# A change to a kernel

A Trainium2 kernel in raw Bass. Each change is traced through the code before it is run; then its result is given, and at the end why.

## The inputs

From the reference program:

~~~python
D_MODEL = 2048
BATCH = 1
SEQ = 256
DEPTH = 1
EPS = 1e-6
HALF_STEP = 0.5
MIX_WIDTH = D_MODEL
A_WIDTH = MIX_WIDTH // 2
A_HEAD_DIM = 128
A_HEADS = A_WIDTH // A_HEAD_DIM
A_CHUNK = 128
B_WIDTH = MIX_WIDTH - A_WIDTH
B_HEAD_DIM = 64
B_HEADS = B_WIDTH // B_HEAD_DIM
B_GROUPS = 2
B_STATE = 128
B_CONV = 4
B_CHUNK = 256
B_CONV_DIM = B_WIDTH + 2 * B_GROUPS * B_STATE
DT_MIN = 0.001
DT_MAX = 0.1
IN_PROJ_DIM = 2 * A_WIDTH + B_WIDTH + B_CONV_DIM + B_HEADS
D_FF = 5504
kernel_name = 'hybrid_gmlp_ssd_macaron_block'
~~~

The reference program's inputs, by name, type and shape:

~~~text
x: float32 [1, 256, 2048]
ffn1_norm_pre: float32 [1, 2048]
ffn1_norm_post: float32 [1, 2048]
ffn1_w_gate: float32 [1, 2048, 5504]
ffn1_w_up: float32 [1, 2048, 5504]
ffn1_w_down: float32 [1, 5504, 2048]
mix_norm_pre: float32 [1, 2048]
mix_norm_post: float32 [1, 2048]
w_in: float32 [1, 2048, 4624]
sgu_norm: float32 [1, 1024]
w_spatial: float32 [1, 8, 128, 128]
b_spatial: float32 [1, 8, 128]
conv_w: float32 [1, 4, 1536]
conv_b: float32 [1, 1536]
dt_bias: float32 [1, 16]
a_log: float32 [1, 16]
d_skip: float32 [1, 16]
ssm_norm: float32 [1, 1024]
w_out: float32 [1, 2048, 2048]
ffn2_norm_pre: float32 [1, 2048]
ffn2_norm_post: float32 [1, 2048]
ffn2_w_gate: float32 [1, 2048, 5504]
ffn2_w_up: float32 [1, 2048, 5504]
ffn2_w_down: float32 [1, 5504, 2048]
~~~

## The kernel

This version passes the check below. Parts that the changes do not touch are left out, as marked.

~~~python
import concourse.bass as bass
from concourse import mybir
from contextlib import ExitStack
F32 = mybir.dt.float32
F32R = mybir.dt.float32r
ACT = mybir.ActivationFunctionType
ALU = mybir.AluOpType
P = 128
EPS = 1e-6
RAW_SLOTS = 4
CHUNK = 16
def hybrid_block(nc, x_in, f1_pre, f1_post, f1_gate, f1_up, f1_down, mix_pre, mix_post, w_in,
                 sgu_norm, w_spatial, b_spatial, conv_w, conv_b, dt_bias, a_log, d_skip, ssm_norm,
                 w_out, f2_pre, f2_post, f2_gate, f2_up, f2_down, out):
    T, D = x_in.shape[1], x_in.shape[2]
    TT = T // P
    KD = D // P
    KF = f1_gate.shape[2] // P
    A_HEADS = w_spatial.shape[1]
    A_WIDTH = A_HEADS * P
    SSM_HEADS = dt_bias.shape[1]
    PAIRS = SSM_HEADS // 2
    B_WIDTH = PAIRS * P
    CONV_TILES = conv_b.shape[1] // P
    TAPS = conv_w.shape[1]
    PAD = TAPS - 1
    GROUPS = (CONV_TILES - PAIRS) // 2
    GROUP_PAIRS = PAIRS // GROUPS
    COL_U, COL_V, COL_Z = 0, A_WIDTH, 2 * A_WIDTH
    COL_CONV = COL_Z + B_WIDTH
    DT_ROW = P - SSM_HEADS
    COL_DT_WINDOW = w_in.shape[2] - P
    assert (T, D, TT, KD, A_HEADS, PAIRS, CONV_TILES, GROUPS) == (256, 2048, 2, 16, 8, 8, 12, 2)
    DOWN = [KF // 4 + (1 if c < KF % 4 else 0) for c in range(4)]
    DOWN_AT = [sum(DOWN[:c]) for c in range(4)]
    W_TILES = 1 + CONV_TILES + A_HEADS + PAIRS + A_HEADS
# ... lines 37 to 41 left out
    CHUNKS = n
    def blocks_of(n):
        for name in ("down1", "down2"):
            if 0 <= n - first[name][0] < 4 * KD:
                return DOWN[(n - first[name][0]) % 4]
        return CHUNK
    PROJ = [("dt", 0, COL_DT_WINDOW)]
# ... lines 49 to 52 left out
    AT = {(kind, index): i for i, (kind, index, _) in enumerate(PROJ)}
    JOBS = {i: [] for i in range(W_TILES)}
# ... lines 55 to 61 left out
    V_NORM_AT = AT["v", A_HEADS - 1] + 2
# ... lines 63 to 70 left out
    SCORES_AT = AT["conv", CONV_TILES - 1] + 2
# ... lines 72 to 77 left out
        diag_at = 8 + 3 * (q // 2) + q % 2
        JOBS[diag_at] += [("diag", q)]
        JOBS[diag_at + 2] += [("decay", q)]
        if q % 2 == 1:
            JOBS[diag_at + 3] += [("decay_exp", q // 2)]
        JOBS[SCORES_AT + 2 + q] += [("masked", q)]
        JOBS[SCORES_AT + 4 + q] += [("mix", q)]
    JOB_ORDER = [job for i in range(W_TILES) for job in JOBS[i]]
    TURNS = [j for j in JOB_ORDER if j[0] in ("dt_rows", "spatial_w", "x_rows", "v_rows")]
    SUMS = [j for j in JOB_ORDER if j[0] in ("decay_sum", "scores", "v_norm", "group_norm")]
    PARAM_ROWS = [("f1_pre", f1_pre), ("f1_post", f1_post), ("mix_pre", mix_pre), ("mix_post", mix_post),
                  ("f2_pre", f2_pre), ("f2_post", f2_post), ("sgu", sgu_norm), ("ssm", ssm_norm),
                  ("conv_b", conv_b)]
    col, column = 0, {}
    for name, vector in PARAM_ROWS:
        column[name] = col
        col += vector.shape[1] // P
    FIRST_ROWS = col
    column["conv_w"] = col
    PARAMS = col + TAPS * CONV_TILES
    assert FIRST_ROWS <= P and TAPS * CONV_TILES <= P
    ctx = ExitStack()
    with ctx:
        at = [(nc.sbuf_base + 31) // 32 * 32]
        def place(name, shape, dtype=F32, offset=None):
            size = 4
            for s in shape[1:]:
                size *= s
            if offset is None:
                offset = at[0]
                at[0] += (size + 31) // 32 * 32
            return nc.alloc_sbuf_tensor_at(name, shape, dtype, offset=offset)
        raw = place("raw", [P, RAW_SLOTS, CHUNK, P])
        high = place("high", [P, 2, CHUNK, P], F32R)
        low = place("low", [P, 2, CHUNK, P], F32R)
        x = place("x", [P, KD, T])
        xg = place("xg", [P, KD, 2 * T], F32R)
        y_at = at[0]
        y = place("y", [P, KD, T])
        low_half = place("low_half", [P, 2, T])
        gate_up = place("gate_up", [P, 2, T])
        total = place("total", [P, T])
        pre_scale = place("pre_scale", [P, T])
        ident = place("ident", [P, P])
        root_table_scratch = place("root_table_scratch", [P, 1])
        ones = place("ones", [P, P])
        params = place("params", [P, PARAMS])
        h_at = at[0]
        h = place("h", [P, KF, 2 * T], F32R)
        h_end = at[0]
        square_sum = gate_up[:, 0, :]
        squares = gate_up[:, 1, :]
        at[0] = h_at
        mixed = place("mixed", [P, KD, 2 * T], F32R)
        mixed_end = at[0]
        TILE = 2 * T * 4
        at[0] = h_at
        token_inverse = place("token_inverse", [P, TT])
        token_scale = place("token_scale", [P, TT])
        scale_diag = place("scale_diag", [P, TT, P])
        at[0] = h_at + 6 * TILE
        x_squares = place("x_squares", [P, KD, T])
        w_rows = place("w_rows", [P, A_HEADS, P])
        assert at[0] <= mixed_end
        decay_group = [place("decay_group0", [P, GROUP_PAIRS, 2, T + P], offset=h_at + 8 * TILE),
                       place("decay_group1", [P, GROUP_PAIRS, 2, T + P], offset=h_at)]
        at[0] = mixed_end
        causal = place("causal", [P, P])
        x_rows = place("x_rows", [P, TT, B_WIDTH])
        w_cols = place("w_cols", [P, A_HEADS, P])
        b_rows = place("b_rows", [P, A_HEADS, P])
        scores = place("scores", [P, GROUPS, T + P])
        diag = place("diag", [P, 2, 2, TT, P])
        conv_in = place("conv_in", [P, 2, T + 8])
        conv = place("conv", [P, T])
        b_state = place("b_state", [P, GROUPS, T])
        c_state = place("c_state", [P, GROUPS, T])
        proj = place("proj", [P, 2, T])
        z_gate = place("z_gate", [P, 2, T])
        v_act = place("v_act", [P, 2, T])
        v_square = place("v_square", [P, T])
        v_gain = place("v_gain", [P, 2, T])
        u_act = place("u_act", [P, 2, T])
        v_sum = place("v_sum", [P, T])
        y_square = place("y_square", [P, T])
        y_sum = place("y_sum", [P, GROUPS, T])
        group_var = place("group_var", [P, T])
        group_scale = place("group_scale", [P, T])
        gate = place("gate", [P, 2, T])
        gated = place("gated", [P, T])
        HT = [P, SSM_HEADS, TT]
# ... lines 169 to 172 left out
            place(name, HT) for name in ("dt_raw", "dt_abs", "dt_exp", "dt_one", "dt_log", "dt_den",
                                         "dt_zero", "dt", "dt_a", "decay_sum"))
        v_var = place("v_var", [P, TT])
        v_scale = place("v_scale", [P, TT])
        assert at[0] <= h_end, (at[0], h_end)
        x_conv = place("x_conv", [P, PAIRS, T], offset=y_at)
        v_rows = place("v_rows", [P, TT, A_WIDTH], offset=y_at + 4 * PAIRS * T)
        at[0] = mixed_end
        x_nat = place("x_nat", [P, TT, D])
        out_nat = place("out_nat", [P, TT, D])
        params_nat = place("params_nat", [P, 2, P])
        assert at[0] <= h_end
        def psum(name, shape):
            return ctx.enter_context(nc.psum_tensor(name, shape, F32))
        acc = [psum("acc0", [P, 2, 512]), psum("acc1", [P, 2, 512])]
        bank_turn = psum("bank_turn", [P, 512])
        bank_decay = psum("bank_decay", [P, 512])
        bank_mix = psum("bank_mix", [P, 512])
        bank_sum = psum("bank_sum", [P, 512])
        bank_spread = bank_mix
        bank_gate = bank_decay
        end_banks = [bank_turn, bank_decay, bank_mix, bank_sum]
        def sem(name):
            return ctx.enter_context(nc.semaphore(name))
        raw_loaded = [sem(f"raw_loaded{s}") for s in range(RAW_SLOTS)]
        high_ready, low_ready, high_used, low_used = (
            sem(s) for s in ("high_ready", "low_ready", "high_used", "low_used"))
        low_half_ready, acc_read = sem("low_half_ready"), sem("acc_read")
        scaled_ready, silu_ready, product_ready, h_high_ready, h_ready = (
            sem(s) for s in ("scaled_ready", "silu_ready", "product_ready", "h_high_ready", "h_ready"))
        squares_ready, square_sum_ready = sem("squares_ready"), sem("square_sum_ready")
        row_sums, variance_ready, inverse_ready, root_ready, diag_made, scale_spread = (
            sem(s) for s in ("row_sums", "variance_ready", "inverse_ready", "root_ready", "diag_made",
                             "scale_spread"))
        pre_scale_ready = sem("pre_scale_ready")
        y_ready, y_scaled, x_ready = sem("y_ready"), sem("y_scaled"), sem("x_ready")
        xg_high_ready, xg_ready = sem("xg_high_ready"), sem("xg_ready")
        x_squares_ready, pool_squares_ready, x_square_sum_ready = (
            sem(s) for s in ("x_squares_ready", "pool_squares_ready", "x_square_sum_ready"))
        x_copied_dve, x_copied_act = sem("x_copied_dve"), sem("x_copied_act")
        x_loaded = [sem(f"x_loaded{q}") for q in range(4)]
        consts_ready, first_params_loaded, params_loaded, params_turned, params_ready = (
            sem(s) for s in ("consts_ready", "first_params_loaded", "params_loaded",
                             "params_turned", "params_ready"))
        root_table = sem("root_table")
        x_turned, out_turned, out_copied, out_copied_act, stored = (
            sem(s) for s in ("x_turned", "out_turned", "out_copied", "out_copied_act", "stored"))
        mixer_loaded, masks_ready, w_masked = sem("mixer_loaded"), sem("masks_ready"), sem("w_masked")
        proj_ready, conv_started, conv_step, conv_act_ready = (
            sem(s) for s in ("proj_ready", "conv_started", "conv_step", "conv_act_ready"))
        turned, turn_read = sem("turned"), sem("turn_read")
        summed, sum_read = sem("summed"), sem("sum_read")
        gate_summed, gate_read, last_u_ready = sem("gate_summed"), sem("gate_read"), sem("last_u_ready")
        dt_step_dve, dt_step_act, dt_ready, da_ready = (
            sem(s) for s in ("dt_step_dve", "dt_step_act", "dt_ready", "da_ready"))
        diag_ready, decay_spread, decay_clamped, decay_exp, decay_ready, x_dt_ready = (
            sem(s) for s in ("diag_ready", "decay_spread", "decay_clamped", "decay_exp", "decay_ready",
                             "x_dt_ready"))
        ssm_out, ssm_read, z_ready, y_gated, y_square_ready, y_sum_ready = (
            sem(s) for s in ("ssm_out", "ssm_read", "z_ready", "y_gated", "y_square_ready", "y_sum_ready"))
        group_step, group_inverse, group_scale_ready, yb_normed, yb_high_ready, yb_ready = (
            sem(s) for s in ("group_step", "group_inverse", "group_scale_ready", "yb_normed",
                             "yb_high_ready", "yb_ready"))
        v_act_ready, v_square_ready, v_gain_ready, v_sum_ready = (
            sem(s) for s in ("v_act_ready", "v_square_ready", "v_gain_ready", "v_sum_ready"))
        v_step, v_inverse, v_scale_ready, v_rows_ready = (
            sem(s) for s in ("v_step", "v_inverse", "v_scale_ready", "v_rows_ready"))
        u_ready, ya_step, ya_raw_ready, ya_high_ready, ya_ready = (
            sem(s) for s in ("u_ready", "ya_step", "ya_raw_ready", "ya_high_ready", "ya_ready"))
        block = ctx.enter_context(nc.Block())
        def at_least(eng, s, value):
            if not (isinstance(value, int) and value <= 0):
                eng.wait_ge(s, value)
        def f32(ap):
            return ap.bitcast(F32)
        def spread(ap, shape, *axes):
            for a in axes:
                ap = ap.unsqueeze(a)
            return ap.to_broadcast(shape)
        def proj_acc(i):
            following = phase("wout")[3]
            return [(1 - following, 0), (following, 1), (following, 0)][(W_TILES - 1 - i) % 3]
        def turn_bank(job):
            spare = acc[1 - phase("wout")[3]][:, 1, :]
            return (bank_turn, spare)[TURNS.index(job) % 2][:, 0:2 * P]
        def param(name, index):
            c = column[name] + index
            return params[:, c:c + 1]
        def phase(name):
            n0, t0 = first[name]
            return n0, n0 % RAW_SLOTS, t0, t0 % 2
        PRE = {"gate1": 0, "proj": 1, "gate2": 2}
        FFNS = [("gate1", "down1", f1_gate, f1_up, f1_down), ("gate2", "down2", f2_gate, f2_up, f2_down)]
        POST = [("down1", "f1_post", 0.25), ("wout", "mix_post", 1.0), ("down2", "f2_post", 0.25)]
        GAIN = ["f1_pre", "mix_pre", "f2_pre"]
        PAIR_ROUNDS = (KF - 2) // 2
        REST = list(range(1 + 2 * PAIR_ROUNDS, KF))
        GROUP = 2
        X_STEPS = ([(0, 1), (1, 2)] + [(k, k + GROUP) for k in range(2, KD - 2, GROUP)]
                   + [(KD - 2, KD - 1), (KD - 1, KD)])
        X_GROUPS = len(X_STEPS)
        IN_GROUPS = KD // GROUP
        def x_tiles(g):
            return slice(*X_STEPS[g])
        def in_tiles(g):
            return slice(GROUP * g, GROUP * (g + 1))
        def steps_within(k):
            return sum(1 for _, end in X_STEPS if end <= k)
        @block.sync
        def _(sp):
            def load(n, s, source, blocks):
                s %= RAW_SLOTS
                at_least(sp, low_ready, n - (RAW_SLOTS - 1))
                sp.dma_start(raw[:, s, 0:blocks, :], source).then_inc(raw_loaded[s], 16)
            def rows(w):
                return w[0].rearrange("(k p) f -> p k f", p=P)
            def gate_up_tile(n, s, gate, up, j):
                load(n, s, rows(gate)[:, :, bass.ds(j * P, P)], KD)
                load(n + 1, s + 1, rows(up)[:, :, bass.ds(j * P, P)], KD)
            def ffn(gate_phase, down_phase, gate, up, down, loaded=0):
                n0, s0, _, _ = phase(gate_phase)
                for j in range(loaded, 3):
                    gate_up_tile(n0 + 2 * j, s0 + 2 * j, gate, up, j)
                with sp.Fori(1, PAIR_ROUNDS) as i:
                    for u in (1, 2):
                        gate_up_tile(i * 4 + (n0 + 2 * u), s0 + 2 * u, gate, up, i * 2 + u)
                for j in REST:
                    gate_up_tile(n0 + 2 * j, s0 + 2 * j, gate, up, j)
                n0, s0, _, _ = phase(down_phase)
                with sp.Fori(0, KD) as d:
                    for c in range(4):
                        load(d * 4 + (n0 + c), s0 + c,
                             rows(down)[:, DOWN_AT[c]:DOWN_AT[c] + DOWN[c], bass.ds(d * P, P)], DOWN[c])
# ... lines 306 to 312 left out
            for name, vector in PARAM_ROWS[1:]:
                c, count = column[name], vector.shape[1] // P
                sp.dma_start(params_nat[c:c + count, 0, :],
                             vector[0].rearrange("(j p) -> j p", p=P)).then_inc(params_loaded, 16)
            sp.dma_start(params_nat[0:TAPS * CONV_TILES, 1, :],
# ... lines 318 to 320 left out
            for i, (_, _, c) in enumerate(PROJ):
                load(n0 + i, s0 + i, rows(w_in)[:, :, c:c + P], KD)
            n0, s0, _, _ = phase("wout")
            with sp.Fori(0, KD // 4) as i:
                for u in range(4):
                    load(i * 4 + (n0 + u), s0 + u, rows(w_out)[:, :, bass.ds(i * (4 * P) + u * P, P)], KD)
            ffn(*FFNS[1])
            out_rows = out[0].rearrange("(t p) d -> p t d", p=P)
            for g in range(4):
                cols = slice(g * 4 * P, (g + 1) * 4 * P)
                sp.wait_ge(out_copied, g + 1)
                sp.dma_start(out_rows[:, 0, cols], out_nat[:, 0, cols]).then_inc(stored, 16)
                sp.wait_ge(out_copied_act, g + 1)
                sp.dma_start(out_rows[:, 1, cols], out_nat[:, 1, cols]).then_inc(stored, 16)
            sp.wait_ge(stored, 8 * 16)
        @block.scalar
        def _(act):
            def split_high(n, s, blocks):
                s %= RAW_SLOTS
                act.wait_ge(raw_loaded[s], n * 4 + (16 - 4 * s))
                at_least(act, high_used, n - 1)
                at_least(act, low_ready, n - 1)
                act.activation(high[:, s % 2, 0:blocks, :], raw[:, s, 0:blocks, :],
                               ACT.Copy).then_inc(high_ready, 1)
            def take_low_half(n_end, t, parity, banks, first_bank=0):
                act.wait_ge(low_used, n_end + 1)
                at_least(act, acc_read, t)
                act.activation(low_half[:, 0:banks, :],
                               acc[parity % 2][:, first_bank:first_bank + banks, T:2 * T],
                               ACT.Copy).then_inc(low_half_ready, 1)
            def hidden_tile(n, s, t, parity, j, f, blocks, norm=None):
                split_high(n + 2, s + 2, blocks[0])
                take_low_half(n + 1, t, parity, 2)
                split_high(n + 3, s + 3, blocks[1])
                if norm is not None:
                    root(2 * norm, 1.0)
                act.wait_ge(scaled_ready, f + 1)
                act.activation(gate_up[:, 0, :], gate_up[:, 0, :], ACT.Silu).then_inc(silu_ready, 1)
                act.wait_ge(product_ready, f + 1)
                act.activation(h[:, bass.ds(j, 1), 0:T], total[:].unsqueeze(1),
                               ACT.Copy).then_inc(h_high_ready, 1)
            def result_tile(n_end, t, parity, d, r, gain, split, norm=None):
                if norm is not None:
                    b, scale = norm
                    act.activation(root_table_scratch[:], ones[:, 0:1], ACT.Sqrt).then_inc(root_table, 1)
                    act.wait_ge(root_table, b + 1)
                    if split is not None:
                        split_high(*split)
                take_low_half(n_end, t, parity, 1)
                if norm is None and split is not None:
                    split_high(*split)
                act.wait_ge(acc_read, t + 1)
                at_least(act, square_sum_ready, r)
                act.activation(squares, total[:], ACT.Square).then_inc(squares_ready, 1)
                if norm is not None:
                    root(2 * b + 1, scale)
                act.activation(y[:, bass.ds(d, 1), :], total[:].unsqueeze(1), ACT.Copy,
                               scale=gain(d)).then_inc(y_ready, 1)
            def root(m, scale):
                act.wait_ge(inverse_ready, m + 1)
                act.activation(token_scale[:], token_inverse[:], ACT.Sqrt, scale=scale).then_inc(root_ready, 1)
            def x_high(p, tiles):
                for k in range(tiles.start, tiles.stop):
                    act.activation(xg[:, k, 0:T], x[:, k, :], ACT.Copy,
                                   scale=param(GAIN[p], k)).then_inc(xg_high_ready, 1)
            def pre_norm(p):
                for g in range(X_GROUPS):
                    act.wait_ge(x_ready, X_GROUPS * (p - 1) + g + 1)
                    x_high(p, x_tiles(g))
                    if g > 0:
                        act.activation(x_squares[:, x_tiles(g - 1), :], x[:, x_tiles(g - 1), :],
                                       ACT.Square).then_inc(x_squares_ready, 1)
            def take_input():
                act.wait_ge(params_ready, 1)
                for g in range(0, IN_GROUPS, 2):
                    act.wait_ge(x_turned, g + 2)
                    act.activation(x[:, in_tiles(g + 1), :],
                                   end_banks[(g + 1) % 4][:].rearrange("p (k t) -> p k t", k=GROUP),
                                   ACT.Copy).then_inc(x_copied_act, 1)
                    act.wait_ge(x_copied_dve, g // 2 + 1)
                    x_high(0, in_tiles(g))
                    act.wait_ge(x_copied_act, g // 2 + 1)
                    x_high(0, in_tiles(g + 1))
                    if g >= IN_GROUPS - 4:
                        c = (g - (IN_GROUPS - 4)) // 2
                        split_high(c, c, CHUNK)
            def ffn(which, gate_phase, down_phase, post_name):
                n0, s0, t0, p0 = phase(gate_phase)
                p = PRE[gate_phase]
                if p == 0:
                    take_input()
                else:
                    pre_norm(p)
                hidden_tile(n0, s0, t0, p0, 0, which * KF, [CHUNK, CHUNK], norm=p)
                with act.Fori(0, PAIR_ROUNDS) as i:
                    for u in (1, 2):
                        hidden_tile(i * 4 + (n0 + 2 * u), s0 + 2 * u, i * 2 + (t0 + u), p0 + u,
                                    i * 2 + u, i * 2 + (which * KF + u), [CHUNK, CHUNK])
                for j in REST:
                    hidden_tile(n0 + 2 * j, s0 + 2 * j, t0 + j, p0 + j, j, which * KF + j,
                                [CHUNK, CHUNK] if j < KF - 1 else DOWN[0:2])
                down(which, down_phase, post_name)
            def down(which, down_phase, post_name):
                n0, s0, t0, p0 = phase(down_phase)
                b = 2 * which
                r0 = b * (KD - 1)
                def tile(n, s, t, parity, d, r, gain, after, norm=None):
                    split_high(n + 2, s + 2, DOWN[2])
                    split_high(n + 3, s + 3, DOWN[3])
                    if after is not None:
                        split_high(n + 4, s + 4, after[0])
                    result_tile(n + 3, t, parity, d, r, gain,
                                None if after is None else (n + 5, s + 5, after[1]), norm)
                def gain_at(d):
                    c = column[post_name]
                    return params[:, bass.ds(d + c, 1)]
                with act.Fori(0, KD // 2 - 1) as i:
                    for u in range(2):
                        tile(i * 8 + (n0 + 4 * u), s0, i * 2 + (t0 + u), p0 + u, i * 2 + u,
                             i * 2 + (r0 + u), gain_at, DOWN[0:2])
                for d in (KD - 2, KD - 1):
                    after = DOWN[0:2] if d < KD - 1 else None if which == 1 else [CHUNK, CHUNK]
                    tile(n0 + 4 * d, s0, t0 + d, p0 + d, d, r0 + d, gain_at, after,
                         (b, POST[b][2]) if d == KD - 1 else None)
            act.dma_start(params_nat[0:KD, 0, :], f1_pre[0].rearrange("(j p) -> j p", p=P)
                          ).then_inc(first_params_loaded, 16)
            ffn(0, "gate1", "down1", "f1_post")
            pre_norm(1)
            n0, s0, t0, p0 = phase("proj")
            act.dma_start(w_rows[:], w_spatial[0].rearrange("h t s -> t h s")).then_inc(mixer_loaded, 16)
            act.dma_start(b_rows[:].rearrange("p h t -> p (h t)"),
                          b_spatial.rearrange("l h t -> l (h t)").to_broadcast([P, A_HEADS * P])
                          ).then_inc(mixer_loaded, 16)
            act.dma_start(dt_bias_rows[:], dt_bias.to_broadcast([P, SSM_HEADS])).then_inc(mixer_loaded, 16)
            act.dma_start(a_rows[:], a_log.to_broadcast([P, SSM_HEADS])).then_inc(mixer_loaded, 16)
            for e in range(2):
                act.dma_start(skip[64 * e:64 * e + 64, :],
                              d_skip[0:1, e:SSM_HEADS:2].to_broadcast([64, PAIRS]),
                              allow_slow_non_contiguous=True).then_inc(mixer_loaded, 16)
            def activate(i):
                kind, k, _ = PROJ[i]
                if kind == "dt":
                    return
                if i < W_TILES - 1:
                    act.wait_ge(proj_ready, i + 1)
                else:
                    act.wait_ge(last_u_ready, 1)
                if kind == "conv":
                    at_least(act, conv_act_ready, k)
                    act.activation(conv[:], conv_in[:, k % 2, 0:T], ACT.Identity,
                                   scale=param("conv_w", k), bias=param("conv_b", k)
                                   ).then_inc(conv_started, 1)
                elif kind == "z":
                    at_least(act, y_gated, k - 1)
                    act.activation(z_gate[:, k % 2, :], proj[:, i % 2, :], ACT.Silu).then_inc(z_ready, 1)
                elif kind == "v":
                    at_least(act, v_square_ready, k - 1)
                    act.activation(v_act[:, k % 2, :], proj[:, i % 2, :], ACT.Gelu).then_inc(v_act_ready, 1)
                    act.wait_ge(v_act_ready, k + 1)
                    if k >= 2:
                        act.wait_ge(turned, TURNS.index(("v_rows", k - 2)) + 1)
                    act.activation(v_gain[:, k % 2, :], v_act[:, k % 2, :], ACT.Copy,
                                   scale=param("sgu", k)).then_inc(v_gain_ready, 1)
                elif kind == "u":
                    at_least(act, ya_raw_ready, k - 1)
                    act.activation(u_act[:, k % 2, :], proj[:, i % 2, :], ACT.Gelu).then_inc(u_ready, 1)
            def conv_silu(c):
                act.wait_ge(conv_step, PAD * (c + 1))
                to = (x_conv[:, c, :] if c < PAIRS else b_state[:, c - PAIRS, :]
                      if c < PAIRS + GROUPS else c_state[:, c - PAIRS - GROUPS, :])
                act.activation(to, conv[:], ACT.Silu).then_inc(conv_act_ready, 1)
            def mixer_job(kind, k):
                if kind == "dt_rows":
# ... lines 494 to 514 left out
                elif kind == "v_root":
                    act.wait_ge(v_inverse, 1)
                    act.activation(v_scale[:], v_var[:], ACT.Sqrt).then_inc(v_scale_ready, 1)
                elif kind == "group_root":
                    act.wait_ge(group_inverse, k + 1)
                    act.activation(group_scale[:], group_var[:], ACT.Sqrt).then_inc(group_scale_ready, 1)
                elif kind == "group_low":
                    act.wait_ge(yb_normed, GROUP_PAIRS * (k + 1))
# ... lines 523 to 541 left out
            def out_tile(n, s, t, parity, d, r, norm=None):
                result_tile(n, t, parity, d, r, lambda d: params[:, bass.ds(d + c, 1)],
                            (n + 2, s + 2, CHUNK), norm)
# ... lines 545 to 557 left out
        def _(dve):
            def split_low(n, s, blocks):
                s %= RAW_SLOTS
                dve.wait_ge(high_ready, n + 1)
                at_least(dve, low_used, n - 1)
                dve.tensor_tensor(low[:, s % 2, 0:blocks, :], raw[:, s, 0:blocks, :],
                                  f32(high[:, s % 2, 0:blocks, :]), ALU.subtract).then_inc(low_ready, 1)
# ... lines 565 to 584 left out
            def result_tile(t, parity, r):
                dve.wait_ge(low_half_ready, t + 1)
                at_least(dve, squares_ready, r)
                dve.tensor_tensor(total[:], acc[parity % 2][:, 0, 0:T], low_half[:, 0, :],
                                  ALU.add).then_inc(acc_read, 1)
            def scale_diagonal(m):
                dve.wait_ge(row_sums, m + 1)
                dve.tensor_scalar(token_inverse[:], bank_sum[:, 0:TT], 1.0 / D, EPS, ALU.mult,
                                  ALU.add).then_inc(variance_ready, 1)
                dve.wait_ge(variance_ready, m + 1)
                dve.reciprocal(token_inverse[:], token_inverse[:]).then_inc(inverse_ready, 1)
                dve.wait_ge(root_ready, m + 1)
                for t in range(TT):
                    last = dve.tensor_scalar(scale_diag[:, t, :], ident[:], token_scale[:, t:t + 1], None,
                                             ALU.mult)
                last.then_inc(diag_made, 1)
            def take_pre_scale(p):
                dve.wait_ge(scale_spread, 2 * p + 1)
                dve.tensor_copy(pre_scale[:], bank_spread[:, 0:T]).then_inc(pre_scale_ready, 1)
                dve.wait_ge(pre_scale_ready, p + 1)
            def scale_y(b, g):
                ys = y[:, x_tiles(g), :]
                dve.tensor_tensor(ys, ys, spread(bank_spread[:, 0:T], [P, ys.shape[1], T], 1),
                                  ALU.mult).then_inc(y_scaled, 1)
            def post_norm(b):
                scale_diagonal(2 * b + 1)
                dve.wait_ge(scale_spread, 2 * b + 2)
                dve.wait_ge(y_ready, KD * (b + 1))
            def x_low(p, tiles):
                for k in range(tiles.start, tiles.stop):
                    dve.wait_ge(xg_high_ready, KD * p + k + 1)
                    dve.scalar_tensor_tensor(xg[:, k, T:2 * T], x[:, k, :], param(GAIN[p], k),
                                             f32(xg[:, k, 0:T]), ALU.mult,
                                             ALU.subtract).then_inc(xg_ready, 1)
# ... lines 619 to 632 left out
            AHEAD = 3
            def update(b):
                post_norm(b)
                for g in range(AHEAD):
                    scale_y(b, g)
                for g in range(X_GROUPS):
                    x_low(b + 1, x_tiles(g))
                    if g + AHEAD < X_GROUPS:
                        scale_y(b, g + AHEAD)
                add_squares(b + 1)
            def ffn(which, gate_phase, down_phase):
                n0, s0, t0, p0 = phase(gate_phase)
                hidden_tile(n0, s0, t0, p0, 0, which * KF, [CHUNK, CHUNK], norm=PRE[gate_phase])
                with dve.Fori(0, PAIR_ROUNDS) as i:
                    for u in (1, 2):
                        hidden_tile(i * 4 + (n0 + 2 * u), s0 + 2 * u, i * 2 + (t0 + u), p0 + u,
                                    i * 2 + u, i * 2 + (which * KF + u), [CHUNK, CHUNK])
                for j in REST:
                    hidden_tile(n0 + 2 * j, s0 + 2 * j, t0 + j, p0 + j, j, which * KF + j,
                                [CHUNK, CHUNK] if j < KF - 1 else DOWN[0:2])
                n0, s0, t0, p0 = phase(down_phase)
                r0 = 2 * which * KD
                def tile(n, s, t, parity, r, after, last=False):
                    split_low(n + 2, s + 2, DOWN[2])
                    split_low(n + 3, s + 3, DOWN[3])
                    if after is not None:
                        split_low(n + 4, s + 4, after[0])
                    result_tile(t, parity, r)
                    if after is not None and not last:
                        split_low(n + 5, s + 5, after[1])
                with dve.Fori(0, KD // 2 - 1) as i:
                    for u in range(2):
                        tile(i * 8 + (n0 + 4 * u), s0, i * 2 + (t0 + u), p0 + u, i * 2 + (r0 + u),
                             DOWN[0:2])
                for d in (KD - 2, KD - 1):
                    after = DOWN[0:2] if d < KD - 1 else None if which == 1 else [CHUNK, CHUNK]
                    tile(n0 + 4 * d, s0, t0 + d, p0 + d, r0 + d, after, d == KD - 1)
# ... lines 670 to 672 left out
            def take_input(g):
                dve.wait_ge(x_turned, g + 1)
                dve.tensor_copy(x[:, in_tiles(g), :],
                                end_banks[g % 4][:].rearrange("p (k t) -> p k t", k=GROUP)
                                ).then_inc(x_copied_dve, 1)
            take_input(0)
            for g in range(IN_GROUPS):
                if g % 2 == 0 and g + 2 < IN_GROUPS:
                    take_input(g + 2)
                dve.wait_ge((x_copied_dve, x_copied_act)[g % 2], g // 2 + 1)
                x_low(0, in_tiles(g))
            split_low(0, 0, CHUNK)
# ... lines 685 to 693 left out
            def conv_taps(c):
                dve.wait_ge(conv_started, c + 1)
                for k in range(1, TAPS):
                    at_least(dve, conv_step, PAD * c + k - 1)
                    dve.scalar_tensor_tensor(conv[:], conv_in[:, c % 2, k:k + T],
                                             param("conv_w", k * CONV_TILES + c), conv[:], ALU.mult,
                                             ALU.add).then_inc(conv_step, 1)
            dt_steps = [0]
            def dt_chain(instruction):
                dt_steps[0] += 1
                instruction.then_inc(dt_step_dve, 1)
                dve.wait_ge(dt_step_dve, dt_steps[0])
# ... lines 706 to 845 left out
        def _(pool):
            pool.memset(ones[:], 1.0).then_inc(consts_ready, 1)
            pool.memset(ident[:], 0.0).then_inc(consts_ready, 1)
            pool.wait_ge(consts_ready, 2)
            pool.affine_select(out=ident[:], in_=ident[:], pattern=[[-1, P]], compare_op=ALU.not_equal,
                               fill=1.0, base=0, channel_multiplier=1).then_inc(consts_ready, 1)
            def sum_squares(b):
                pool.wait_ge(squares_ready, b * KD + 1)
                pool.tensor_copy(square_sum, squares).then_inc(square_sum_ready, 1)
                with pool.Fori(1, KD - 1) as d:
                    pool.wait_ge(squares_ready, d + (b * KD + 1))
                    pool.wait_ge(square_sum_ready, d + b * (KD - 1))
                    pool.tensor_tensor(square_sum, square_sum, squares, ALU.add).then_inc(square_sum_ready, 1)
            def add_residual(b):
                for g in range(X_GROUPS):
                    pool.wait_ge(y_scaled, X_GROUPS * b + g + 1)
                    xs = x[:, x_tiles(g), :]
                    pool.tensor_tensor(xs, xs, y[:, x_tiles(g), :], ALU.add).then_inc(x_ready, 1)
            def squares_of(tiles):
                xs = x[:, tiles, :]
                pool.tensor_tensor(x_squares[:, tiles, :], xs, xs, ALU.mult).then_inc(pool_squares_ready, 1)
            def split_low(n, s):
                s %= RAW_SLOTS
                pool.wait_ge(low_ready, n)
                pool.wait_ge(high_ready, n + 1)
                pool.wait_ge(low_used, n - 1)
                pool.tensor_tensor(low[:, s % 2, :, :], raw[:, s, :, :], f32(high[:, s % 2, :, :]),
                                   ALU.subtract).then_inc(low_ready, 1)
            def last_squares(p):
                pool.wait_ge(x_ready, X_GROUPS * p)
                squares_of(x_tiles(X_GROUPS - 1))
            for g in range(IN_GROUPS):
                pool.wait_ge((x_copied_dve, x_copied_act)[g % 2], g // 2 + 1)
                squares_of(in_tiles(g))
            sum_squares(0)
# ... lines 881 to 910 left out
            def square_v(k):
                pool.wait_ge(v_act_ready, k + 1)
                pool.tensor_tensor(v_square[:], v_act[:, k % 2, :], v_act[:, k % 2, :],
                                   ALU.mult).then_inc(v_square_ready, 1)
                pool.wait_ge(v_square_ready, k + 1)
                if k == 0:
                    pool.tensor_copy(v_sum[:], v_square[:]).then_inc(v_sum_ready, 1)
                else:
                    pool.tensor_tensor(v_sum[:], v_sum[:], v_square[:], ALU.add).then_inc(v_sum_ready, 1)
                pool.wait_ge(v_sum_ready, k + 1)
            ACTIVATED = {"v": v_act_ready, "z": z_ready, "u": u_ready}
# ... lines 922 to 953 left out
            sum_squares(2)
            add_residual(2)
        @block.tensor
        def _(pe):
            def chunk(n, s, blocks, moving, k0, bank, start, stop, order=None, wait_for=None,
                      between=None):
                order = order or list(range(blocks))
                pe.wait_ge(high_ready, n + 1)
                for b in order:
                    if wait_for is not None:
                        wait_for(k0 + b)
                    last = pe.matmul(bank, high[:, s % 2, b, :], moving[:, k0 + b, :],
                                     start=start and b == order[0], stop=False)
                last.then_inc(high_used, 1)
                if between is not None:
                    between()
                pe.wait_ge(low_ready, n + 1)
                for b in order:
                    last = pe.matmul(bank[:, 0:T], low[:, s % 2, b, :], moving[:, k0 + b, 0:T],
                                     start=False, stop=stop and b == order[-1])
                last.then_inc(low_used, 1)
            LAG = 5
            def first_chunks(n, s, p, banks):
                pe.wait_ge(high_ready, n + 1)
                pe.wait_ge(low_ready, n + 1)
                def block(c, k):
                    ends = k == KD - 1
                    product = pe.matmul(banks[c], high[:, (s + c) % 2, k, :], xg[:, k, :],
                                        start=(k == 0), stop=False)
                    if ends:
                        product.then_inc(high_used, 1)
                    product = pe.matmul(banks[c][:, 0:T], low[:, (s + c) % 2, k, :], xg[:, k, 0:T],
                                        start=False, stop=ends)
                    if ends:
                        product.then_inc(low_used, 1)
                for k in range(KD + LAG):
                    if k < KD:
                        pe.wait_ge(xg_ready, KD * p + k + 1)
                        block(0, k)
                    if k == LAG:
                        pe.wait_ge(high_ready, n + 2)
                        pe.wait_ge(low_ready, n + 2)
                    if k >= LAG:
                        block(1, k - LAG)
            def token_sums(sources):
                for t in range(TT):
                    for source in sources:
                        last = pe.matmul(bank_sum[:, t:t + 1], source[:, t * P:(t + 1) * P], ones[:, 0:1],
                                         start=source is sources[0], stop=source is sources[-1])
                last.then_inc(row_sums, 1)
            def spread_scale(m):
                pe.wait_ge(diag_made, m + 1)
                pe.matmul(bank_spread[:, 0:T], ones[:], scale_diag[:].rearrange("p t l -> p (t l)"),
                          start=True, stop=True).then_inc(scale_spread, 1)
            def post_norm(b):
                pe.wait_ge(square_sum_ready, (KD - 1) * (b + 1))
                pe.wait_ge(variance_ready, 2 * b + 1)
                if b == 1:
                    pe.wait_ge(sum_read, len(SUMS))
                pe.wait_ge(squares_ready, KD * (b + 1))
                token_sums([square_sum, squares])
                spread_scale(2 * b + 1)
            def pre_sums(p):
                pe.wait_ge(x_square_sum_ready, 3 * (p + 1))
                at_least(pe, variance_ready, 2 * p)
                token_sums([x_squares[:, k, :] for k in range(4)])
            def hidden_tile(n, s, t, parity, norm=None):
                at_least(pe, acc_read, t - 1)
                bank = acc[parity % 2]
                chunk(n, s, KD, xg, 0, bank[:, 0, :], True, True,
                      between=None if norm is None else lambda: pre_sums(norm))
                if norm is not None:
                    spread_scale(2 * norm)
                chunk(n + 1, s + 1, KD, xg, 0, bank[:, 1, :], True, True)
            def ffn(which, gate_phase, down_phase):
                n0, s0, t0, p0 = phase(gate_phase)
                p = PRE[gate_phase]
                at_least(pe, acc_read, t0 - 1)
                if p == 0:
                    for c in range(2):
                        chunk(n0 + c, s0 + c, KD, xg, 0, acc[p0][:, c, :], True, True,
                              wait_for=lambda k: pe.wait_ge(xg_ready, k + 1))
                        if c == 0:
                            turn_other_params()
                else:
                    first_chunks(n0, s0, p, [acc[p0][:, 0, :], acc[p0][:, 1, :]])
                if p == 0:
                    pe.wait_ge(params_ready, 2)
                hidden_tile(n0 + 2, s0 + 2, t0 + 1, p0 + 1, norm=p)
                hidden_tile(n0 + 4, s0 + 4, t0 + 2, p0 + 2)
                with pe.Fori(1, PAIR_ROUNDS) as i:
                    for u in (1, 2):
                        hidden_tile(i * 4 + (n0 + 2 * u), s0 + 2 * u, i * 2 + (t0 + u), p0 + u)
                for j in REST:
                    hidden_tile(n0 + 2 * j, s0 + 2 * j, t0 + j, p0 + j)
                n0, s0, t0, p0 = phase(down_phase)
                def tile(n, t, parity):
                    at_least(pe, acc_read, t - 1)
                    for c in range(4):
                        pe.wait_ge(h_ready, which * KF + DOWN_AT[c] + DOWN[c])
                        chunk(n + c, s0 + c, DOWN[c], h, DOWN_AT[c], acc[parity % 2][:, 0, :],
                              c == 0, c == 3)
                with pe.Fori(0, KD // 2) as i:
                    for u in range(2):
                        tile(i * 8 + (n0 + 4 * u), i * 2 + (t0 + u), p0 + u)
                post_norm(2 * which)
            params_bank = acc[1][:, 0, :]
            def turn_params(source, rows, c):
                return pe.transpose(params_bank[:, c:c + rows], source[0:rows, :], ident[0:rows, 0:rows])
            def turn_other_params():
                pe.wait_ge(first_params_loaded, 16)
                pe.wait_ge(params_loaded, 16 * len(PARAM_ROWS))
                pe.wait_ge(params_ready, 1)
                turn_params(params_nat[:, 0, :], FIRST_ROWS, 0)
                turn_params(params_nat[:, 1, :], PARAMS - FIRST_ROWS, P).then_inc(params_turned, 1)
            def transpose(to, source):
                return pe.transpose(to, source, ident[:])
            pe.wait_ge(consts_ready, 3)
            pe.wait_ge(first_params_loaded, 16)
            turn_params(params_nat[:, 0, :], KD, 0).then_inc(params_turned, 1)
            for g in range(IN_GROUPS):
                if g % 2 == 0:
                    pe.wait_ge(x_loaded[g // 2], 16)
                if g >= 4:
                    pe.wait_ge((x_copied_dve, x_copied_act)[g % 2], (g - 4) // 2 + 1)
                for k in range(GROUP):
                    for t in range(TT):
# ... lines 1081 to 1084 left out
            def turn_begins(job):
                n = TURNS.index(job)
                at_least(pe, turn_read, n - 1)
                return turn_bank(job)
            def sum_begins(job):
                n = SUMS.index(job)
                if n == 0:
                    pe.wait_ge(variance_ready, 3)
                else:
                    pe.wait_ge(sum_read, n)
            def mixer_job(kind, k):
# ... lines 1096 to 1116 left out
                elif kind == "decay_sum":
# ... lines 1118 to 1120 left out
                    H = SSM_HEADS
                    pe.matmul(bank_sum[:, 0:H], causal[:], dt_a[:, :, 0], start=True, stop=True)
                    pe.matmul(bank_sum[:, H:2 * H], ones[:], dt_a[:, :, 0], start=True, stop=False)
                    pe.matmul(bank_sum[:, H:2 * H], causal[:], dt_a[:, :, 1], start=False,
                              stop=True).then_inc(summed, 1)
                elif kind == "scores":
                    sum_begins(job)
                    pe.wait_ge(conv_act_ready, CONV_TILES)
                    pe.matmul(bank_sum[:, 0:T], b_state[:, k, 0:P], c_state[:, k, :], start=True, stop=True)
                    pe.matmul(bank_sum[:, T:T + P], b_state[:, k, P:T], c_state[:, k, P:T], start=True,
                              stop=True).then_inc(summed, 1)
                elif kind == "decay":
                    pe.wait_ge(diag_ready, k + 1)
                    at_least(pe, decay_clamped, k)
                    pe.matmul(bank_decay[:], ones[:], diag[:, k % 2].rearrange("p e t l -> p (e t l)"),
                              start=True, stop=True).then_inc(decay_spread, 1)
                elif kind == "mix":
                    decay = decay_group[k // GROUP_PAIRS][:, k % GROUP_PAIRS]
# ... lines 1139 to 1141 left out
                    for e in range(2):
                        rows, head = slice(64 * e, 64 * e + 64), slice(k * P + 64 * e, k * P + 64 * e + 64)
                        pe.matmul(bank_mix[rows, 0:T], x_rows[:, 0, head], decay[:, e, 0:T], start=True,
                                  stop=False)
                        last = pe.matmul(bank_mix[rows, P:T], x_rows[:, 1, head], decay[:, e, T:T + P],
                                         start=False, stop=True)
                    last.then_inc(ssm_out, 1)
                elif kind == "v_norm":
                    sum_begins(job)
                    pe.wait_ge(v_sum_ready, A_HEADS)
                    for t in range(TT):
                        last = pe.matmul(bank_sum[:, t:t + 1], v_sum[:, t * P:(t + 1) * P], ones[:, 0:1],
                                         start=True, stop=True)
                    last.then_inc(summed, 1)
                elif kind == "group_norm":
                    sum_begins(job)
                    pe.wait_ge(y_sum_ready, GROUP_PAIRS * (k + 1))
                    pe.matmul(bank_sum[:, 0:T], ones[:], y_sum[:, k, :], start=True,
                              stop=True).then_inc(summed, 1)
                elif kind == "gate_sum":
                    pe.wait_ge(v_rows_ready, TT)
# ... lines 1163 to 1166 left out
                    for c in range(TT):
                        last = pe.matmul(bank_gate[:, c * P:(c + 1) * P], v_rows[:, c, k * P:(k + 1) * P],
                                         w_cols[:, k, :], start=True, stop=True)
                    last.then_inc(gate_summed, 1)
            n0, s0, t0, p0 = phase("proj")
            pe.wait_ge(acc_read, t0)
            def bank_of(i):
                accumulator, bank = proj_acc(i)
                return acc[accumulator][:, bank, :]
            first_chunks(n0, s0, 1, [bank_of(0), bank_of(1)])
            for i in range(W_TILES):
                if i > 1:
                    pe.wait_ge(acc_read, t0 + i - 2)
                    chunk(n0 + i, s0 + i, KD, xg, 0, bank_of(i), True, True,
                          between=(lambda: pre_sums(1)) if i == 2 else None)
                    if i == 2:
# ... lines 1183 to 1187 left out
            def mixed_ready(k):
                if k == order[0]:
                    pe.wait_ge(yb_ready, GROUPS)
                if k == 0:
                    pe.wait_ge(ya_ready, A_HEADS - 1)
                if k == A_HEADS - 1:
                    pe.wait_ge(ya_ready, A_HEADS)
            with pe.Fori(0, KD // 4) as i:
                for u in range(4):
                    at_least(pe, acc_read, i * 4 + (t0 + u - 1))
                    chunk(i * 4 + (n0 + u), s0 + u, KD, mixed, 0, acc[(p0 + u) % 2][:, 0, :], True, True,
                          order=order, wait_for=mixed_ready)
            post_norm(1)
# ... lines 1201 to 1215 left out
_INS = ["x", "ffn1_norm_pre", "ffn1_norm_post", "ffn1_w_gate", "ffn1_w_up", "ffn1_w_down",
# ... lines 1217 to 1219 left out
def kernel(**inputs):
# ... lines 1221 to 1225 left out
    for name in _INS:
        a = np.ascontiguousarray(inputs[name])
        arrays[f"in_{name}"] = a
        args.append(nc.dram_tensor(f"in_{name}", a.shape, mybir.dt.from_np(a.dtype), kind="ExternalInput").ap())
    shape = inputs["x"].shape
    out = nc.dram_tensor("out_x", shape, F32, kind="ExternalOutput").ap()
# ... lines 1232 to 1235 left out
~~~

## The check

Each version is built for the chip and then run in the instruction-level simulator with its race detector on. The run must end, and the outputs must be finite and agree with the reference within bounds. A version can fail by a data race, a semaphore race, a deadlock, NaN or inf, wrong values, a read of memory that it has not written, or a refusal by the build. The simulator fills memory that was never written with NaN and refuses most reads of bytes that still belong to an earlier tile.

## Change 1, to the kernel above

~~~diff
--- before.py
+++ after.py
@@ -119,7 +119,7 @@
         total = place("total", [P, T])
         pre_scale = place("pre_scale", [P, T])
         ident = place("ident", [P, P])
-        root_table_scratch = place("root_table_scratch", [P, 1])
+        table_scratch = place("table_scratch", [P, 1])
         ones = place("ones", [P, P])
         params = place("params", [P, PARAMS])
         h_at = at[0]
@@ -214,7 +214,7 @@
         consts_ready, first_params_loaded, params_loaded, params_turned, params_ready = (
             sem(s) for s in ("consts_ready", "first_params_loaded", "params_loaded",
                              "params_turned", "params_ready"))
-        root_table = sem("root_table")
+        table_loaded = sem("table_loaded")
         x_turned, out_turned, out_copied, out_copied_act, stored = (
             sem(s) for s in ("x_turned", "out_turned", "out_copied", "out_copied_act", "stored"))
         mixer_loaded, masks_ready, w_masked = sem("mixer_loaded"), sem("masks_ready"), sem("w_masked")
@@ -362,8 +362,8 @@
             def result_tile(n_end, t, parity, d, r, gain, split, norm=None):
                 if norm is not None:
                     b, scale = norm
-                    act.activation(root_table_scratch[:], ones[:, 0:1], ACT.Sqrt).then_inc(root_table, 1)
-                    act.wait_ge(root_table, b + 1)
+                    act.activation(table_scratch[:], ones[:, 0:1], ACT.Sqrt).then_inc(table_loaded, 1)
+                    act.wait_ge(table_loaded, b + 2)
                     if split is not None:
                         split_high(*split)
                 take_low_half(n_end, t, parity, 1)
@@ -444,6 +444,9 @@
                          (b, POST[b][2]) if d == KD - 1 else None)
             act.dma_start(params_nat[0:KD, 0, :], f1_pre[0].rearrange("(j p) -> j p", p=P)
                           ).then_inc(first_params_loaded, 16)
+            act.wait_ge(consts_ready, 1)
+            act.activation(table_scratch[:], ones[:, 0:1], ACT.Silu).then_inc(table_loaded, 1)
+            act.wait_ge(table_loaded, 1)
             ffn(0, "gate1", "down1", "f1_post")
             pre_norm(1)
             n0, s0, t0, p0 = phase("proj")
@@ -995,6 +998,9 @@
                         pe.wait_ge(low_ready, n + 2)
                     if k >= LAG:
                         block(1, k - LAG)
+            def keep_warm(count):
+                for _ in range(count):
+                    pe.matmul(bank_turn[:, 0:P], ones[:], ones[:], start=True, stop=True)
             def token_sums(sources):
                 for t in range(TT):
                     for source in sources:
@@ -1006,13 +1012,16 @@
                 pe.matmul(bank_spread[:, 0:T], ones[:], scale_diag[:].rearrange("p t l -> p (t l)"),
                           start=True, stop=True).then_inc(scale_spread, 1)
             def post_norm(b):
+                keep_warm(8)
                 pe.wait_ge(square_sum_ready, (KD - 1) * (b + 1))
                 pe.wait_ge(variance_ready, 2 * b + 1)
                 if b == 1:
                     pe.wait_ge(sum_read, len(SUMS))
                 pe.wait_ge(squares_ready, KD * (b + 1))
                 token_sums([square_sum, squares])
+                keep_warm(5)
                 spread_scale(2 * b + 1)
+                keep_warm(9)
             def pre_sums(p):
                 pe.wait_ge(x_square_sum_ready, 3 * (p + 1))
                 at_least(pe, variance_ready, 2 * p)
@@ -1030,6 +1039,7 @@
                 p = PRE[gate_phase]
                 at_least(pe, acc_read, t0 - 1)
                 if p == 0:
+                    keep_warm(9)
                     for c in range(2):
                         chunk(n0 + c, s0 + c, KD, xg, 0, acc[p0][:, c, :], True, True,
                               wait_for=lambda k: pe.wait_ge(xg_ready, k + 1))
~~~

### Trace

1. Hunks in order.
 - `root_table_scratch` becomes `table_scratch`: SBUF `[P, 1]`, same place and size.
 - Semaphore `root_table` becomes `table_loaded`.
 - `result_tile` on ACT uses the new names, and its wait goes from `b + 1` to `b + 2`.
 - ACT before `ffn(0, ...)`: a wait on `consts_ready` 1, a Silu activation from `ones` into `table_scratch` with an increment, and a wait on `table_loaded` 1.
 - PE gets `keep_warm(count)`: `count` matmuls of `ones` by `ones` into `bank_turn[:, 0:P]`, with no wait and no increment.
 - PE `post_norm` gets `keep_warm(8)`, `keep_warm(5)` and `keep_warm(9)`.
 - PE `ffn` with `p == 0` gets `keep_warm(9)` before the first chunks.

2. The rename. The printed users are the allocation and `result_tile`, and both were changed. The size is unchanged, so every later SBUF offset is the same. Whether a left-out line names the old scratch cannot be seen.

3. Count of `table_loaded`. The new activation brings it to 1. `norm` is passed with b = 0 (down1), b = 1 (wout, by the POST numbering; its caller is left out) and b = 2 (down2). The increments reach 2, 3 and 4, and the waits are 2, 3 and 4. Only ACT increments this semaphore, one increment per wait, so each wait is met by exactly one activation. The write-after-write on `table_scratch` is ordered by the same waits.

4. Does `consts_ready >= 1` prove that `ones` is written? Pool issues `pool.memset(ones[:], 1.0)` first, then the `ident` memset, each with an increment of 1, and only the third instruction waits for 2. The Trainium skill (GPSIMD Engine Reference) says a core starts instruction N+1 when it has finished its share of N, and that an instruction completes when all eight cores are done. The `ident` memset therefore cannot complete before the `ones` memset, and value 1 means that `ones` is written. The wait comes after the parameter DMA on ACT's queue and Pool depends on nothing before it, so no cycle arises.

5. Legality of `keep_warm`. Both operands are F32 `[P, P]` in SBUF, and the output is 128 fp32 columns in one PSUM bank. PE passes `pe.wait_ge(consts_ready, 3)` before any of these matmuls, so `ones` is ready. `start=True, stop=True` overwrites, so nothing accumulates and no stale bits matter. What remains is who else uses `bank_turn`.

6. Users of `bank_turn`. `end_banks = [bank_turn, bank_decay, bank_mix, bank_sum]`, so it is slot 0 of the input transposes. `turn_bank` gives it to half of the mixer's turn jobs. In the input phase IN_GROUPS = KD // GROUP = 8, and group g sits in `end_banks[g % 4]`, so groups 0 and 4 use `bank_turn`. A group is GROUP x TT x 128 = 512 columns, the whole bank.

7. The input loop on PE, by hand.
 - Groups 0 to 3: no wait on a copy.
 - g = 4: waits `x_copied_dve >= (4-4)//2+1 = 1`, so group 0 is copied out; then group 4 is transposed into `bank_turn`.
 - g = 5: waits `x_copied_act >= 1`, group 1.
 - g = 6: waits `x_copied_dve >= 2`, groups 0 and 2.
 - g = 7: waits `x_copied_act >= 2`, groups 1 and 3.
 The copy of group 4 is DVE's third increment (even groups 0, 2, 4, 6). No printed wait in this loop asks for `x_copied_dve >= 3`. The loop's body, lines 1081 to 1084, is left out.

8. Question: is anything between the loop and the new `keep_warm(9)` ordered after DVE's copy of group 4? In `ffn`, the lines before it are `pe.wait_ge`-free except `at_least(pe, acc_read, t0 - 1)`. For gate1, the first phase, t0 is 0, so the value is -1 and `at_least` emits nothing. The first wait after the new matmuls is inside `chunk`: `pe.wait_ge(high_ready, n + 1)`, and then `xg_ready`, k + 1. Those come too late to guard the nine matmuls.

9. When does DVE read group 4? `take_input(0)`, then at loop g = 0 `take_input(2)` and `x_low(0, in_tiles(0))`, at g = 1 `x_low` for group 1, and at g = 2 `take_input(4)`, which does `dve.tensor_copy(x[:, in_tiles(4), :], end_banks[0]...)`. The two `x_low` calls wait on `xg_high_ready` up to 4, so ACT must first produce the high halves of four tiles. PE's transposes of groups 5 to 7 need only the copies of groups 0 to 3 (ACT's second odd copy for group 3, DVE's second for group 2). DVE's copy of group 4 therefore need not have started, nor finished, when PE reaches `keep_warm(9)`.

10. Consequence. PE writes columns 0 to 127 of `bank_turn`, all partitions, with the value 128, while DVE's read of the same columns is pending or running. The PE write and the DVE read are ordered only by `x_turned` before the read; nothing puts the read before the new write. The Trainium skill (PSUM page) says a TensorE write and a VectorE read on one bank and quadrant collide without arbitration. If PE is early, the first 128 tokens of tile k = 8 would be overwritten before they are copied into `x`. Either way the access pair is unordered, which is a finding.

11. The `post_norm` calls. At b = 0 the input copies are long past: the products needed all `xg_ready`, which DVE signals after those copies. At b = 1 PE has waited in the wout chunks for `high_ready` counts that ACT raises after its last mixer copy out of `bank_turn`; part of the turn jobs is left out. At b = 2 the same holds, and the output transposes that follow are PE's own writes, which start and complete in program order. Inside `post_norm`, `bank_sum` and `bank_spread` are other banks, so the sums are not disturbed.

12. Weighing. The counts in steps 3 and 4 hold, and the `post_norm` placements are ordered as far as printed. The nine matmuls before the first chunks have no wait on the third DVE copy, so a write to a PSUM bank is unordered against a pending read on every schedule. Wrong values in `x` would follow from it, but the race detector is expected to meet the unordered pair first. The forecast is a data race on `bank_turn`.

Verdict before the run: it fails with a data race (chance of passing: 4 in 100).

### Result

The version failed with a data race.

~~~text
PsumBankConflict: PSUM bank conflict (core 0): PE WRITE(bank_turn) and the earlier DVE READ(bank_turn) both use PSUM bank 4, partitions 0-31, and nothing orders them: the earlier instruction is DVE instruction #8 and engine PE is only synchronized with DVE instructions through #3.
Prior Instruction I-1936 : DVE TensorCopy wait:S[x_turned]>=5 out=[dt.float32@x_52_set+2048:[[4096, 128], [1, 512]]] in=[dt.float32@bank_turn_set:[[512, 128], [1, 512]]]  update:S[x_copied_dve]++1
Current Instruction I-3640 :  PE Matmult out=[dt.float32@bank_turn_set:[[512, 128], [1, 128]]] in=[dt.float32@ones_61_set:[[128, 128], [1, 128]], dt.float32@ones_61_set:[[128, 128], [1, 128]]] start_tensor_calc=True stop_tensor_calc=True tile_size=(128, 128) tile_position=(0, 0) 
Prior Instruction Traceback:
  File
~~~

## Trying a fix

Steps 7 to 10 found it. DVE instruction #8, with `x_turned` at least 5, is the group 4 copy; PE knows DVE only through #3 when `keep_warm(9)` writes `bank_turn`, PSUM bank 4. The warming matmuls need a wait on the third `x_copied_dve` increment; the traceback is cut.

~~~diff
--- before.py
+++ after.py
@@ -1040,4 +1040,5 @@
                 at_least(pe, acc_read, t0 - 1)
                 if p == 0:
+                    pe.wait_ge(x_copied_dve, 3)
                     keep_warm(9)
                     for c in range(2):
~~~

Group 4 is the last input group in `bank_turn`, and its copy makes the third `x_copied_dve` increment; the fourth follows on the same engine. By then PE has issued every input transpose, and the copy needs nothing that PE issues later, so no cycle appears. The remaining risk is a hidden race at `post_norm(1)`, where the last reader of `bank_turn` is likely ordered through `high_ready`, on partly left-out lines. Chance of passing: 90 in 100.

The patched version passed the check.

The run confirms the cure, though it was not made on a chip: the wait names exactly the last input copy out of `bank_turn`, and it holds back only the warming matmuls, since the first chunk waits for `high_ready`, which ACT first raises after its own wait for `x_copied_dve` 3. It gives up any overlap of the nine warming matmuls with that copy and keeps every edit of the change. The forecast's remark on `post_norm(1)` rested on left-out lines; the check met no fault there, but no run tested that hunk alone.

## Why change 1 failed

The rule, from the Trainium skill's PSUM page, is that two engines on one bank and quadrant need an order, since a chip does not arbitrate: overlap raises an error and damages data. Before the change, the next writers of `bank_turn` came after the gate1 chunks had waited for every `xg_ready` of the input, which DVE raises after its copies. The run stopped at the missing order and showed no damage.

The trace in hindsight. The forecast of a data race on `bank_turn` was right, and steps 7 to 10 decided it.

Some steps rested on unseen lines: step 7 on a loop whose body is partly left out, step 8 on a t0 whose definition is left out, and step 11 on left-out turn and output lines. Step 3 took b = 1 from the numbering.

The patched version keeps the other edits and passes, so the open points on `table_loaded`, the early `consts_ready` wait, the renamed names and the `post_norm` calls raise no objection in the check. For a chip that settles nothing.

To carry over. When a matmul is added that writes a PSUM bank already in use, find the earlier accesses of other engines to that bank and quadrant and check that TensorE is ordered after the last of them, by a wait for its count or through a chain of other waits; a wait for an earlier copy alone is not enough.
